# Transformer layers: differential attention, routed experts, adaLN modulation, latent attention, gated feed-forward

A Trainium2 kernel in raw Bass, and a series of changes to it. Each change is traced through the code, then its result is given.

The program fills five instruction queues (`PE`, `V`, `A`, `G`, `SP`). Each `op` returns a pair of semaphore and count, and later operations name such pairs as their waits. Weights pass through ring slots: `arrive` holds the token of a load and `release` hands the slot on. The eight PSUM banks `P[0]` to `P[7]` are guarded by `free[b]`, and `bank()` deals them out in rotation. Twelve adaLN blocks are multiplied by `ada`, copied to a row buffer `AD[k]`, then transposed and summed into `MOD` by `ada_cols`, partly during the projections and partly during the attention loop. Expert, latent-attention and feed-forward phases follow and reuse `TMP`, `TO`, `B1`, `B2` and `B3`, mostly under tokens of the same kind.

## The inputs

The reference program's inputs, by name, type and shape:

~~~text
x: float32 [1, 512, 1024]
g_attn: float32 [1, 1024]
w_in: float32 [1, 1024, 3072]
qn_g: float32 [1, 64]
kn_g: float32 [1, 64]
lam_q1: float32 [1, 64]
lam_k1: float32 [1, 64]
lam_q2: float32 [1, 64]
lam_k2: float32 [1, 64]
subln_g: float32 [1, 128]
sb_out_g: float32 [1, 64]
rel_bias: float32 [32, 4]
w_o: float32 [1, 1024, 1024]
g_ffn: float32 [1, 1024]
w_router_g: float32 [1, 1024, 4]
b_router_g: float32 [1, 4]
w_router_e: float32 [1, 1024, 32]
b_router_e: float32 [1, 32]
w1: float32 [1, 32, 1024, 512]
w3: float32 [1, 32, 1024, 512]
w2: float32 [1, 32, 512, 1024]
c_2: float32 [1, 1024]
ctx_2: float32 [1, 256, 1024]
c_ctx_2: float32 [1024]
w_ada_2: float32 [1, 1024, 6144]
b_ada_2: float32 [1, 6144]
g_pre_mix_2: float32 [1, 1024]
g_post_mix_2: float32 [1, 1024]
g_pre_ffn_2: float32 [1, 1024]
g_post_ffn_2: float32 [1, 1024]
w_in_2: float32 [1, 1024, 928]
g_q_a_2: float32 [1, 256]
w_q_b_2: float32 [1, 256, 768]
g_kv_a_2: float32 [1, 128]
w_kv_b_2: float32 [1, 128, 1024]
w_fourier_2: float32 [1, 4, 128, 128]
w_out_2: float32 [1, 1024, 1024]
w_gate_2: float32 [1, 1024, 2816]
w_up_2: float32 [1, 1024, 2816]
w_down_2: float32 [1, 2816, 1024]
~~~

## The kernel

This version passes the check below. Parts that the changes do not touch are left out, as marked.

~~~python
from contextlib import ExitStack
import numpy as np
import concourse.bass as bass
from concourse import mybir
F32 = mybir.dt.float32
F32R = mybir.dt.float32r
SBUF_BYTES = 229376
I32 = mybir.dt.int32
ALU = mybir.AluOpType
ACT = mybir.ActivationFunctionType
AX = mybir.AxisListType.X
EPS = 1e-6
NSLOT = 5
SLOT = 4096
CAP = 64
NE = 32
NOVF = 15
NTILE = NE + NOVF
NEG = -1e30
LN_EXP = 6
N_PARAM = 927
EARLY = 2
C_ID, C_BLK, C_ONE, C_NTRI, C_NONE, C_STRI, C_REV, C_IOTA, C_IE, C_THR, C_PERM, C_I99, C_THH, C_FOLD, C_END = (
    0, 128, 256, 384, 512, 640, 768, 896, 1024, 1056, 1064, 1192, 1200, 1208, 1272)
def flat(x):
    for y in x:
        if y is None:
            continue
        if isinstance(y, list):
            yield from flat(y)
        else:
            yield y
class Queue:
    def __init__(self, sem):
        self.sem, self.n, self.items = sem, 0, []
    def op(self, fn, *after):
        self.n += 1
        self.items.append((fn, list(flat(after)), self.sem, 1))
        return (self.sem, self.n)
    def dma(self, line, fn, *after):
        line.n += 16
        self.items.append((fn, list(flat(after)), line.sem, 16))
        return (line.sem, line.n)
    def raw(self, fn):
        self.items.append((fn, None, None, 0))
# ... lines 46 to 57 left out
    def __init__(self, sem):
        self.sem, self.n = sem, 0
def program(nc, I, out):
    ctx = ExitStack()
    with ctx:
        body(nc, ctx, I, out)
def body(nc, ctx, I, out):
    base, end = {}, [-(-(SBUF_BYTES - nc.sbuf_bytes_remaining) // 32) * 32]
    def sb(name, shape, dt=F32):
# ... lines 67 to 69 left out
        return nc.alloc_sbuf_tensor_at(name, shape, dt, offset=base[name])
    def again(name, shape, on, at=0):
        return nc.alloc_sbuf_tensor_at(name, shape, F32R, offset=base[on] + 4 * at)
    def sem(name):
        return ctx.enter_context(nc.semaphore(name))
    nline = [0]
    def line():
        nline[0] += 1
        return Line(sem(f"d{nline[0]}"))
    def DUMP(name, ap, *after):
        if DBG is None:
            return
        d = nc.dram_tensor("dbg_" + name, tuple(ap.shape), F32, kind="ExternalOutput").ap()
        l_ = line()
        DBG.append(name)
        G.dma(l_, lambda e: e.dma_start(d, ap), *after)
    PE, V, A, G, SP = (Queue(sem(n)) for n in ("pe", "dve", "act", "pool", "sp"))
    ring = sb("ring", [128, NSLOT, SLOT])
    X = sb("X", [128, 4, 1024])
# ... lines 89 to 91 left out
    TO = sb("TO", [128, 4096])
    TMP = sb("TMP", [128, 4096])
    CST = sb("CST", [128, C_END])
    PRM = sb("PRM", [128, N_PARAM + 320])
    LW = sb("LW", [128, 512])
    SMI = sb("SMI", [128, 12], I32)
    ps = ctx.enter_context(nc.psum_tensor("ps", [128, 8, 512], F32))
    psf = ps[:, :, :].rearrange("p b n -> p (b n)")
    P = [ps[:, b, :] for b in range(8)]
    free = [None] * 8
    ydram = nc.dram_tensor("yslots", (NTILE * CAP, 1024), F32, kind="Internal").ap()
    bdram = nc.dram_tensor("biasrow", (4, 640), F32, kind="Internal").ap()
# ... lines 104 to 117 left out
    def prm(n):
        at[0] += n
        assert at[0] <= N_PARAM + 320
        return PRM[:, at[0] - n:at[0]]
# ... lines 122 to 128 left out
    WR = prm(512).rearrange("p (c n) -> p c n", c=8)
    RB = prm(4)[0:32, :]
    assert at[0] == N_PARAM
    MOD = prm(96).rearrange("p (k r) -> p k r", r=2)
# ... lines 133 to 141 left out
    S = prm(8).rearrange("p (j t) -> p j t", j=2)
# ... lines 143 to 147 left out
    def kview(w, c0, c1):
        return w[:, c0:c1].rearrange("(c p) n -> p c n", p=128)
    def item(*parts):
        items.append(parts)
# ... lines 152 to 165 left out
    def slot_at(i, lo, hi):
        k = where[i]
        return ring[:, k, lo:hi] if k < NSLOT else (B3[:, 0:4096], B3[:, 4096:8192], TO)[k - NSLOT][:, lo:hi]
    def slot(i, n, cols, at=0):
        return slot_at(i, at, at + n * cols).rearrange("p (c n) -> p c n", c=n)
# ... lines 171 to 176 left out
    def release(i, tok):
        released[i] = tok
        more()
# ... lines 180 to 190 left out
    I_ADA = len(items)
    for b in range(12):
        item((0, 8, 512, kview(I["w_ada_2"][0], 512 * b, 512 * b + 512)))
    I_WO = len(items)
    for h in range(2):
        item((0, 8, 512, kview(I["w_o"][0], 512 * h, 512 * h + 512)))
    I_EXP = len(items)
# ... lines 198 to 206 left out
    I_OUT = len(items)
    for h in range(2):
        item((0, 8, 512, kview(I["w_out_2"][0], 512 * h, 512 * h + 512)))
    I_GU = len(items)
# ... lines 211 to 213 left out
    I_DN = len(items)
# ... lines 215 to 228 left out
    OHB = TMP[0:32, 3072:3712]
    tbias = A.dma(lb, lambda e: e.dma_start(OHB, I["OHB"]))
    def ln_exp_table():
        A.raw(lambda e: e.add_instruction(mybir.InstLoadActFuncSet(
            name=nc.get_next_instruction_name(), engine=e.engine, act_func_set_id=LN_EXP, ins=[], outs=[])))
    def rstd(dst, src, n, *after):
        t = A.op(lambda e: e.activation(dst, src, ACT.Ln, scale=1.0 / n, bias=epsc[0:src.shape[0], :]), *after, teps)
        return A.op(lambda e: e.activation(dst, dst, ACT.Exp, scale=-0.5), t)
    teps = V.op(lambda e: e.memset(epsc, EPS))
    ln_exp_table()
    def transposes(b, pieces, *after):
        def go(e):
            for o, s in pieces:
                last = e.transpose(o, s, ident[0:s.shape[0], 0:s.shape[0]])
            return last
        return PE.op(go, *after)
    def mms(seq, *after):
        def go(e):
            for o, l, r, st, sp in seq:
                last = e.matmul(o, l, r, start=st, stop=sp, skip_group_check=True)
            return last
        return PE.op(go, *after)
    def acc(o, pairs):
        n = len(pairs)
        return [(o, l, r, k == 0, k == n - 1) for k, (l, r) in enumerate(pairs)]
    def halves(high, low, src, *after):
        th = A.op(lambda e: e.activation(high, src, ACT.Copy), *after)
        return V.op(lambda e: e.tensor_tensor(low, src, high, ALU.subtract), th)
    def scaled_halves(high, low, src, scale, *after):
        th = A.op(lambda e: e.activation(high, src, ACT.Identity, scale=scale), *after)
        return V.op(lambda e: e.scalar_tensor_tensor(out=low, in0=src, scalar=scale, in1=high, op0=ALU.mult, op1=ALU.subtract), th)
    def three(o, lh, ll, rh, rl, first, last):
        return [(o, lh, rh, first, False), (o, lh, rl, False, False), (o, ll, rh, False, last)]
    nb = [0]
    def bank():
        nb[0] = (nb[0] + 1) % 8
        return nb[0]
    def row_stats(src, junk, after):
# ... lines 267 to 270 left out
        return res
    def rows_to_cols(src, dst, after, scale, bias=None):
        last = []
        for c in range(8):
# ... lines 275 to 287 left out
    def scale_rows(dst, src, t, *after):
        return [A.op(lambda e, k=k: e.activation(dst[:, k, :], src[:, k, :], ACT.Identity, scale=rs[:, k:k + 1]), t[k], *after) if k % 2 else
                V.op(lambda e, k=k: e.tensor_scalar(dst[:, k, :], src[:, k, :], rs[:, k:k + 1], None, ALU.mult), t[k], *after)
                for k in range(4)]
    def by_chunk(seq, chunks, *after):
        n = len(seq) // len(chunks)
        for c, tok in enumerate(chunks):
            t = mms(seq[n * c:n * c + n], tok, *after)
        return t
# ... lines 297 to 301 left out
    TBR = [TMP[:, a:a + 512] for a in (0, 512, 3072, 3584)]
# ... lines 303 to 315 left out
    HH, HL = (again(n, [128, 8, 512], o) for n, o in (("HH", "B23"), ("HL", "TO")))
# ... lines 317 to 320 left out
    QX = ring[:, 4, :].rearrange("p (s m n) -> p s m n", s=2, m=4)
    dq1, sq1 = QX[:, 0], QX[:, 1]
    tz = [G.op(lambda e, z=z: e.memset(z, 0.0)) for z in (dq[64:128], dq1[0:64], sq[64:128], sq1[0:64])]
    hold, hold_n = {}, [0]
    def col_norm(dst, src, b, n, ind, gain, after, gready, tmp=TMP[:, 1024:3072], nb=None):
        k = hold_n[0] = 1 - hold_n[0]
        w = src.shape[1]
        sqr, den = ((TO[:, 0:512], LW[:, 0:512]) if tmp is None else
                    (tmp[:, 1024 * k + 512 * j:1024 * k + 512 * j + w] for j in range(2)))
        t = A.op(lambda e: e.activation(sqr, src, ACT.Square), after, hold.get(k))
        b2 = bank() if nb is None else nb
        t = mms([(P[b2][:, 0:w], ind, sqr, True, True)], t, free[b2])
        t = A.op(lambda e: e.activation(den, P[b2][:, 0:w], ACT.Ln, scale=1.0 / n, bias=epsc), t, hold.get(k), teps)
        free[b2] = t
        t = A.op(lambda e: e.activation(den, den, ACT.Exp, scale=-0.5), t)
        dsts = dst if isinstance(dst, list) else [dst]
        w_ = 128 // len(dsts)
        for j, d in enumerate(dsts):
            r = slice(w_ * j, w_ * j + w_)
            t = V.op(lambda e, d=d, r=r: e.scalar_tensor_tensor(out=d[r], in0=src[r], scalar=gain[r], in1=den[r], op0=ALU.mult,
                                                                op1=ALU.mult), t, gready)
        hold[k] = t
        if b is not None:
            free[b] = t
        return t
    UH, UL = ([again(f"{n}{k}", [128, 1024], "ring", SLOT * 3 + 2048 * k + a) for k in range(2)] for n, a in (("UH", 0), ("UL", 1024)))
    free_u = [None, None]
    def split_u(bufs, n, src, *after):
        hi, lo = (w[n % 2][:, :].rearrange("p (c n) -> p c n", c=src.shape[1]) for w in bufs)
        return hi, lo, halves(hi, lo, src, free_u[n % 2], *after)
    def cols_done(name, m, b, t):
        if name == "sk":
            free[b] = V.op(lambda e: e.tensor_copy(sk[:, m, :], P[b]), t, tbr)
        elif name == "sq":
            for j, d in enumerate((sq, sq1)):
                r = slice(64 * j, 64 * j + 64)
                u = A.op(lambda e, d=d, r=r: e.activation(d[r, m, :], P[b][r, :], ACT.Copy, scale=0.125), t)
            free[b] = u
        else:
            col_norm([dq[:, m, :], dq1[:, m, :]] if name == "dq" else dk[:, m, :], P[b], b, 64, blk,
                     qg if name == "dq" else kg, t, tqg)
        ready[name].append(free[b])
# ... lines 363 to 374 left out
    for c in range(8):
# ... lines 376 to 378 left out
        t = transposes(b, [(P[b][:, 128 * k:128 * k + 128], xn[:, k, 128 * c:128 * c + 128]) for k in range(4)], tx, free[b], tcst)
        free[b] = scaled_halves(HH[:, c, :], HL[:, c, :], P[b], g_attn[:, c:c + 1], t, tprm)
        thT.append(free[b])
    CS = LW[:, 0:256].rearrange("p (k r) -> p k r", r=32)
    ce = small[:, 0:16].rearrange("p (k r) -> p k r", r=2)
    t = A.op(lambda e: e.activation(ce, cc, ACT.Exp, scale=-1.0), tprm)
    t = V.op(lambda e: e.tensor_scalar(ce, ce, 1.0, None, ALU.add), t)
    t = V.op(lambda e: e.reciprocal(ce, ce), t)
    t1 = V.op(lambda e: e.memset(CS, 0.0))
    tCS = V.op(lambda e: e.tensor_tensor(CS[:, :, 0:2], cc, ce, ALU.mult), t, t1)
    AD = [B1[:, 2048 + 512 * g:2560 + 512 * g] for g in range(3)] + [B2[:, 2048 + 512 * g:2560 + 512 * g] for g in range(3)]
    free_ad, tm, adb, adt = [None] * 6, [], {}, {}
    def ada_buffer(b):
        return b if b < EARLY else 3 + b % 3
    def ada(b, on, *after):
        w = slot(I_ADA + b, 8, 512)
        t = mms([(P[on][32 * (c % 4):32 * (c % 4) + 32, :], CS[:, c, :], w[:, c, :], c < 4, c >= 4) for c in range(8)],
                tCS, arrive[I_ADA + b], free[on])
        release(I_ADA + b, t)
        k = ada_buffer(b)
        def rows():
            free[on] = free_ad[k] = V.op(lambda e: e.tensor_copy(AD[k], P[on]), t, free_ad[k], *after)
        return rows
    def ada_cols(b, on):
        k = ada_buffer(b)
        t = transposes(on, [(P[on][:, 128 * j:128 * j + 128], AD[k][:, 128 * j:128 * j + 128]) for j in range(4)], free_ad[k], free[on])
        free_ad[k] = t
        v = P[on].rearrange("p (j g r) -> p j r g", j=4, g=4)[:, :, 0:2, :]
        m = MOD[:, 4 * b:4 * b + 4, :]
        free[on] = V.op(lambda e: e.tensor_reduce(m, v, AX, ALU.add), t)
        tm.append(V.op(lambda e: e.tensor_tensor(m, m, bada[:, 4 * b:4 * b + 4].unsqueeze(2).to_broadcast([128, 4, 2]), ALU.add),
                       free[on], tprm))
    later = None
    lz = line()
    early = {18: 0, 21: 1}
    for n in range(24):
        name, u = names[n // 4], n % 4
        if 4 <= n < 4 + NOVF:
            tzero = A.dma(lz, lambda e, n=n: e.dma_start(
                ydram[CAP * (NE + n - 4):CAP * (NE + n - 3), :].rearrange("p (m n) -> p m n", m=2), dq[64:128, 0:2, :]), tz)
        hi, lo, t = ahead
        if name[1] != "v":
            b = bank()
            t = by_chunk([x for c in range(8) for x in three(P[b], hi[:, c, :], lo[:, c, :], HH[:, c, :], HL[:, c, :], c == 0, c == 7)],
                         thT if n == 0 else [thT], t, free[b])
        else:
            if u == 0:
                vb = [bank() for _ in range(4)]
            t = mms([x for k in range(4) for c in range(2) for x in three(
                P[vb[k]], HH[:, 2 * u + c, 128 * k:128 * k + 128], HL[:, 2 * u + c, 128 * k:128 * k + 128], hi[:, c, :], lo[:, c, :],
                u == 0 and c == 0, u == 3 and c == 1)], thT, t, [free[b] for b in vb] if u == 0 else None)
        free_u[n % 2] = t
        if n - 1 in early:
            ada_cols(early[n - 1], bank())
        if n < 23:
            ahead = proj_unit(n + 1)
        if later:
            cols_done(*later)
        later = (name, u, b, t) if name[1] != "v" else None
        if n in early:
            ada(early[n], bank(), thT)()
        if name[1] == "v" and u == 3:
            dst = dv if name == "dv" else sv
            for k, b in enumerate(vb):
                free[b] = A.op(lambda e, b=b, k=k, dst=dst: e.activation(dst[:, k, :], P[b], ACT.Copy), t, free_ad[0:3])
                ready[name].append(free[b])
    tproj = t
    TB = TO[:, 0:2048].rearrange("p (h n) -> p h n", h=4)
    OD = TO[:, 2048:4096].rearrange("p (t n) -> p t n", t=4)
    tTB = []
    for h in range(4):
        b = bank()
        t2 = mms([(P[b], rev, TBR[h], True, True)], tTBR, free[b], tcst)
        free[b] = V.op(lambda e, h=h, b=b: e.tensor_copy(TB[:, h, :], P[b]), t2)
        tTB.append(free[b])
    tTB.append(V.op(lambda e: e.memset(TB[0:64, :, 448:512], NEG), tTB))
    lj = LW[:, 256:320]
    tl = []
    for j in range(2):
        tl.append(V.op(lambda e, j=j: e.tensor_tensor_reduce(
            lj, lam[:, 128 * j:128 * j + 64], lam[:, 128 * j + 64:128 * j + 128], 1.0, 0.0,
            ALU.mult, ALU.add, lt[:, j:j + 1]), tprm, tl))
    t = A.op(lambda e: e.activation(lt[:, 2:4], lt[:, 0:2], ACT.Exp), tl)
    t = V.op(lambda e: e.tensor_tensor(nlam, lt[:, 3:4], lt[:, 2:3], ALU.subtract), t)
    tlam = V.op(lambda e: e.tensor_scalar(nlam, nlam, -0.2, None, ALU.add), t)
    tslg = V.op(lambda e: e.tensor_scalar(slg, slg, 0.8, None, ALU.mult), tprm)
    E = [[TMP[:, 1024 * k + 512 * j:1024 * k + 512 * j + 512] for j in range(2)] for k in range(3)]
    WT = [TMP[:, 3072 + 512 * k:3584 + 512 * k] for k in range(2)]
# ... lines 467 to 469 left out
    def da_scores(i):
        qt, h = q_items[i]
        W = 128 * qt + 128
        k, p = i % 3, 2 * (i % 2)
        t = mms([(P[p + j][:, 0:W], (dq, dq1)[j][:, h, 128 * qt:128 * qt + 128], dk[:, h, 0:W], True, True) for j in range(2)],
                ready["dq"], ready["dk"], free[p], free[p + 1])
        m2, n2 = mx[:, 2 * k:2 * k + 2], nm[:, 2 * k:2 * k + 2]
        tj = []
        for j in range(2):
            u = V.op(lambda e, j=j: e.tensor_tensor_reduce(
                E[k][j][:, 0:W], P[p + j][:, 0:W], TB[:, h, 512 - W:512], 1.0, -3e38, ALU.add, ALU.max, m2[:, j:j + 1]),
                t, tTB, free_e[k], tl)
            free[p + j] = u
            tj.append(u)
        u = V.op(lambda e: e.tensor_scalar(n2, m2, -1.0, None, ALU.mult), tj)
        negm[i] = u
    def da_exp(i):
        qt, h = q_items[i]
        W = 128 * qt + 128
# ... lines 489 to 492 left out
    def da_norm(i):
        qt, h = q_items[i]
        W = 128 * qt + 128
        k = i % 3
        z2, r2 = zz[:, 2 * k:2 * k + 2], rz[:, 2 * k:2 * k + 2]
        u = V.op(lambda e: e.reciprocal(r2, z2), expd[i])
        u1 = V.op(lambda e: e.tensor_scalar(r2[:, 1:2], r2[:, 1:2], nlam, None, ALU.mult), u, tlam)
        u2 = V.op(lambda e: e.tensor_scalar(E[k][0][:, 0:W], E[k][0][:, 0:W], r2[:, 0:1], None, ALU.mult), u)
        wdone[i] = V.op(lambda e: e.scalar_tensor_tensor(out=E[k][0][:, 0:W], in0=E[k][1][:, 0:W], scalar=r2[:, 1:2],
                                                         in1=E[k][0][:, 0:W], op0=ALU.mult, op1=ALU.add), u1, u2)
    def da_turn(i):
        qt, h = q_items[i]
        W = 128 * qt + 128
# ... lines 506 to 508 left out
        free_e[k] = t
        free[4] = A.op(lambda e: e.activation(WT[w][:, 0:W], P[4][:, 0:W], ACT.Copy), t, free_wt[w])
    def da_out(i):
        qt, h = q_items[i]
        w, b = i % 2, 6 + qt % 2
        t = mms(acc(P[b][:, 128 * h:128 * h + 128],
                    [(WT[w][:, 128 * c:128 * c + 128], dv[:, c, 128 * h:128 * h + 128]) for c in range(qt + 1)]),
                free[4], free[b] if h == 0 else None, ready["dv"])
        free_wt[w] = t
        if h == 3:
            free[b] = A.op(lambda e: e.activation(OD[:, qt, :], P[b], ACT.Copy), t)
            odone.append(free[b])
    turns = list(range(10))
    for i in range(18):
        if i < 16:
            da_scores(i)
# ... lines 525 to 528 left out
        if 1 <= i < 17:
            da_norm(i - 1)
        if i in turns:
            rows = ada(EARLY + turns.index(i), 5, tTB)
        if i - 1 in turns:
            ada_cols(EARLY + turns.index(i - 1), 4)
        if i in turns:
            rows()
        if i >= 2:
            da_out(i - 2)
    t = V.op(lambda e: e.tensor_scalar(Am, MOD[:, 8:16, :], 1.0, None, ALU.add), tm)
    tmod = [V.op(lambda e: e.tensor_tensor(Am, Am, g_pre.unsqueeze(2).to_broadcast([128, 8, 2]), ALU.mult), t)]
    t = V.op(lambda e: e.tensor_scalar(Af, MOD[:, 32:40, 0], 1.0, None, ALU.add), tm)
    tmod.append(V.op(lambda e: e.tensor_tensor(Af, Af, g_pref, ALU.mult), t))
    tmod.append(V.op(lambda e: e.tensor_tensor(GPm, MOD[:, 16:24, 0], g_post, ALU.mult), tm))
    tmod.append(V.op(lambda e: e.tensor_tensor(GPf, MOD[:, 40:48, 0], g_postf, ALU.mult), tm))
    oT = B2.rearrange("p (c n) -> p c n", c=8)
    LP = [TMP[:, 1280 * k:1280 * k + 1280] for k in range(2)]
    AE = [TMP[:, 2560:3840], B2[:, 0:1280], ring[:, 3, 2560:3840]]
    LH = [again("LH0", [128, 1280], "ring", SLOT * 3), again("LH1", [128, 1280], "B1")]
    LL = [again("LL0", [128, 1280], "ring", SLOT * 3 + 1280), again("LL1", [128, 1280], "TO", 512)]
    TRI = again("TRI", [128, 256], "ring", SLOT * 3 + 3840)
    ntr, nor = TRI[:, 0:128], TRI[:, 128:256]
    off = [0, 512, 896, 1152]
    grp = [(0, 512), (512, 896), (896, 1280)]
    after_da = [odone, tmod, wdone[15], free_e, free_wt, tproj]
    free_lp, free_ae, free_lh = [after_da] * 2, [after_da] * 3, [after_da] * 2
    ttri = V.op(lambda e: e.tensor_copy(TRI[:, :], CST[:, C_NTRI:C_NTRI + 256]), after_da)
# ... lines 557 to 571 left out
    def place(i, c):
        b = 3 * (i % 2) + min(c, 2)
        lo = 256 if c == 3 else 0
        return P[b][:, lo:lo + 512 - 128 * c]
    blocks = [[0], [1], [2, 3]]
    def select(d, t):
        return G.op(lambda e: e.affine_select(out=d, in_=d, compare_op=ALU.is_gt, fill=0.0, base=0,
                                              pattern=[[1, 128]], channel_multiplier=-1), t)
# ... lines 580 to 625 left out
    def sb_norm(m):
        hold.update({0: list(sb_hold), 1: list(sb_hold)})
        sbn.append(col_norm(oT[:, 4 + m, :], oT[:, 4 + m, :], None, 64, blk, sbg, sbout[m], tprm, None, 6 + m % 2))
        sb_hold.append(sbn[-1])
    toT = [None] * 8
    OH_, OL_ = (again(n, [128, 8, 512], "B23", 4096 + 4096 * k) for k, n in enumerate(("OH", "OL")))
    VH, VL = ([again(f"{n}{k}", [128, 1024], "B1", 2048 * k + a) for k in range(2)] for n, a in (("VH", 0), ("VL", 1024)))
# ... lines 633 to 702 left out
    D = TMP[:, 0:3584]
# ... lines 704 to 714 left out
    def v(fn, *after):
        return V.op(fn, (V.sem, V.n), *after)
    def tt(o, a, b, op, *after):
        return v(lambda e: e.tensor_tensor(o, a, b, op), *after)
# ... lines 719 to 722 left out
    def red(o, a, op):
        return v(lambda e: e.tensor_reduce(o, a, AX, op))
    def bc(a, n):
        return a.unsqueeze(len(a.shape)).to_broadcast(list(a.shape) + [n])
    def mid(a, n):
        return a.unsqueeze(1).to_broadcast([a.shape[0], n, a.shape[1]])
    b = bank()
    LT = TMP[:, 3584:4096]
# ... lines 731 to 736 left out
    L = tmp(4, 36)
# ... lines 738 to 762 left out
    MM = tmp(2, 4, 32)
    for j, oh in enumerate((oh1, oh2)):
        tt(MM[:, j].rearrange("p t (g n) -> p t g n", g=4), oh.unsqueeze(2).to_broadcast([128, 4, 4, 8]), bc(goh, 8), ALU.mult)
    MS = tmp(4, 32)
# ... lines 767 to 781 left out
    def each(a):
        return a.unsqueeze(1).unsqueeze(1).to_broadcast([128, 2, 4, 32])
# ... lines 784 to 817 left out
    SI = SMI[:, 0:8].rearrange("p (j t) -> p j t", j=2)
# ... lines 819 to 822 left out
    OH = [B2[:, 512 * k:512 * k + 512].rearrange("p (t n) -> p t n", t=4) for k in range(2)]
    OHX = B2[:, 1024:1536].rearrange("p (t n) -> p t n", t=4)
    XT = [B2[:, 1536 + 1024 * k:2560 + 1024 * k].rearrange("p (c n) -> p c n", c=8) for k in range(2)]
    SL = TMP[0:64, 0:512]
    HG = [TMP[0:64, 512 + 512 * k:1024 + 512 * k] for k in range(2)]
    HT = [TMP[:, 1536 + 256 * k:1792 + 256 * k].rearrange("p (f n) -> p f n", f=4) for k in range(2)]
    YS = [TMP[:, 2048 + 512 * k:2560 + 512 * k] for k in range(2)]
# ... lines 830 to 842 left out
    def gather(p):
        t = onehots(p)
        k = p % 2
        ts_ = []
        for n in range(2):
            seq = []
            for q in range(4):
                c = 4 * n + q
                seq += acc(P[n][:, 128 * q:128 * q + 128], [(xn[:, i, 128 * c:128 * c + 128], OH[k][:, i, :]) for i in range(4)])
            u = mms(seq, t, txn, free[n])
            free_oh[k] = u
            free[n] = V.op(lambda e, n=n: e.tensor_tensor(
                XT[k][:, 4 * n:4 * n + 4, :], P[n].rearrange("p (c n) -> p c n", c=4), bc(g_ffn[:, 4 * n:4 * n + 4], 128), ALU.mult),
                u, free_xt[k])
            ts_.append(free[n])
        xtok[p] = ts_
    hgt = {}
    def up(e_):
        p, q, k = e_ // 2, e_ % 2, e_ % 2
        i = I_EXP + 3 * e_
        w1, w3 = slot(i, 8, 512), slot(i + 1, 8, 512)
        b = 2 + k
        seq = []
        for c in range(8):
            x = XT[p % 2][:, c, 64 * q:64 * q + 64]
            seq.append((P[b][64:128, :], x, w1[:, c, :], c == 0, c == 7))
            seq.append((P[b][0:64, :], x, w3[:, c, :], c == 0, c == 7))
        t = mms(seq, xtok[p], arrive[i], arrive[i + 1], free[b])
        release(i, t)
        release(i + 1, t)
        free_xt[p % 2] = t
        u = A.op(lambda e: e.activation(SL, P[b][64:128, :], ACT.Silu), t, hgt.get(e_ - 1), start)
        free[b] = V.op(lambda e: e.tensor_tensor(HG[k], P[b][0:64, :], SL, ALU.mult), u, free_hg[k])
        hgt[e_] = free[b]
    def turn(e_):
        k = e_ % 2
        t = transposes(4, [(P[4][:, 64 * f:64 * f + 64], HG[k][:, 128 * f:128 * f + 128]) for f in range(4)], hgt[e_], free[4])
        free_hg[k] = [t, hgt[e_]]
        free[4] = V.op(lambda e: e.tensor_copy(HT[k], P[4][:, 0:256].rearrange("p (f n) -> p f n", f=4)), t, free_ht[k])
    def down(e_):
        k = e_ % 2
        i = I_EXP + 3 * e_ + 2
        w2 = slot(i, 4, 1024)
        b = 6 + k
        seq = []
        for f in range(4):
            for h in range(2):
                seq.append((P[b][64 * h:64 * h + 64, :], HT[k][:, f, :], w2[:, f, 512 * h:512 * h + 512], f == 0, f == 3))
        t = mms(seq, free[4], arrive[i], free[b])
        free_ht[k] = t
        release(i, t)
        free[b] = A.op(lambda e: e.activation(YS[k], P[b], ACT.Copy), t, free_ys[k], start)
        for h in range(2):
            free_ys[k] = A.dma(yline[k], lambda e, h=h: e.dma_start(
                ydram[CAP * e_:CAP * e_ + CAP, 512 * h:512 * h + 512], YS[k][64 * h:64 * h + 64, :]), free[b])
    hcT = TO[:, 0:2048].rearrange("p (c n) -> p c n", c=8)
    crows = TO[:, 2048:4096].rearrange("p (t n) -> p t n", t=2)
    tcs, thc = [], []
    def context():
        ln_exp_table()
        st, rt, u = sso[:, 0:2], rso[:, 0:2], [tcx, start]
        for k in range(2):
            u.append(A.op(lambda e, k=k: e.activation(TMP[:, 3072:4096], crows[:, k, :], ACT.Square, accum_out=st[:, k:k + 1]), u))
        t = rstd(rt, st, 1024, u)
        t = [V.op(lambda e, k=k: e.tensor_scalar(crows[:, k, :], crows[:, k, :], rt[:, k:k + 1], None, ALU.mult), t) for k in range(2)]
        tcs.extend(t)
    def context_cols(c):
        u = transposes(5, [(P[5][:, 256 * d + 128 * k:256 * d + 128 * k + 128], crows[:, k, 128 * (c + d):128 * (c + d) + 128])
                           for d in range(2) for k in range(2)], tcs, free[5])
        for d in range(2):
            free[5] = V.op(lambda e, d=d: e.tensor_scalar(
                hcT[:, c + d, :], P[5][:, 256 * d:256 * d + 256], Am[:, c + d, 1:2], MOD[:, c + d, 1:2], ALU.mult, ALU.add), u, tmod)
        thc.append(free[5])
    gather(0)
    for e_ in range(NE + 1):
        if e_ == 25:
            gone = released[max(j for j in range(len(items)) if where[j] == NSLOT + 2)]
            tcx = SP.dma(line(), lambda e: e.dma_start(crows, I["ctx_2"][0].rearrange("(t p) n -> p t n", p=128)), gone)
        if e_ == 27:
            context()
        if e_ < NE:
            if e_ == NE - 1:
                turn(e_ - 1)
            up(e_)
        if e_ in (28, 29):
            context_cols(4 * (e_ - 28))
        if e_ >= 1:
            if e_ < NE - 1 or e_ == NE:
                turn(e_ - 1)
            down(e_ - 1)
        if e_ in (28, 29):
            context_cols(4 * (e_ - 28) + 2)
        if e_ % 2 == 1 and e_ + 1 < NE:
            gather(e_ // 2 + 1)
    ydone = [free_ys[0], free_ys[1]]
    i1, iw, i0 = I_IN2, I_IN2 + 1, I_IN2 + 2
    W1, W0 = slot(i1, 8, 416), slot(i0, 8, 512)
    WQ = slot(iw, 2, 768)
    WKV = slot_at(iw, 1536, 2560)
    WF = slot(iw, 4, 128, 2560)
    QB = [ring[0:96, 3, 512 * h:512 * h + 512] for h in range(8)]
    KB = [ring[0:96, 4, 768 * h:768 * h + 768] for h in range(5)] + [TO[0:96, 1024 + 768 * h:1792 + 768 * h] for h in range(3)]
    KR = KB[0][64:96, :]
    KVc = ring[:, 4, 3840:4096]
    kraw_c, kraw = TO[:, 3328:3584], TO[:, 3584:4096]
    tK = []
    def turned_keys(b, src):
        return [(P[b][32 * (c % 4):32 * (c % 4) + 32, 0:src.shape[2]], W1[:, c, 384:416], src[:, c, :], c < 4, c >= 4)
                for c in range(8)]
    def keys(m, lo, hi, src, *after):
        b = bank()
        t = mms([(P[b][:, 0:hi - lo], WKV[:, 128 * m:128 * m + 128], src, True, True)], *after, free[b])
        fr = []
        for j in range(2):
            d, sr = KB[2 * m + j][0:64, lo:hi], P[b][64 * j:64 * j + 64, 0:hi - lo]
            fr.append(A.op(lambda e, d=d, sr=sr: e.activation(d, sr, ACT.Copy), t) if j else V.op(lambda e, d=d, sr=sr: e.tensor_copy(d, sr), t))
        free[b] = fr
        tK.extend(fr)
    ln_exp_table()
    bx0, bx1, bx2 = bank(), bank(), bank()
    t0 = mms(acc(P[bx0][:, 0:256], [(W1[:, c, 256:384], hcT[:, c, :]) for c in range(8)]), thc, arrive[i1], free[bx0])
    t1 = mms(turned_keys(bx1, hcT), free[bx1])
    t = A.op(lambda e, bx0=bx0: e.activation(LW[:, 0:256], P[bx0][:, 0:256], ACT.Square), t0)
    free[bx1] = u = V.op(lambda e, bx1=bx1: e.tensor_copy(kraw_c, P[bx1][:, 0:256]), t1)
    t = mms([(P[bx2][:, 0:256], ones, LW[:, 0:256], True, True)], t, free[bx2])
    u = mms([(P[bx1][64:96, 0:256], fold, kraw_c, True, True)], u)
    t = free[bx2] = A.op(lambda e, bx2=bx2: e.activation(LW[:, 256:512], P[bx2][:, 0:256], ACT.Ln, scale=1.0 / 128, bias=epsc), t)
    t = A.op(lambda e: e.activation(LW[:, 256:512], LW[:, 256:512], ACT.Exp, scale=-0.5), t)
    tkvc = free[bx0] = V.op(lambda e, bx0=bx0: e.scalar_tensor_tensor(
        out=KVc, in0=P[bx0][:, 0:256], scalar=kvg, in1=LW[:, 256:512], op0=ALU.mult, op1=ALU.mult), t, tprm)
    tkr = [V.op(lambda e, bx1=bx1: e.tensor_copy(KR[:, 0:256], P[bx1][64:96, 0:256]), u)]
    free[bx1] = tkr[0]
    for m in range(4):
        keys(m, 0, 256, KVc, tkvc, arrive[iw])
    tctx = [tkr, tK[:]]
    goV, goP, goA, lV, lP, lA, lW1, lW3, lW2, lY = (sem(f"loop{n}") for n in range(10))
    WX1, WX3 = (B[:, 0:4096].rearrange("p (c n) -> p c n", c=8) for B in (B3, B2))
    WX2 = ring[:, 3, :].rearrange("p (c n) -> p c n", c=4)
    OX = [TMP[:, 256 * j:256 * j + 256].rearrange("p (t n) -> p t n", t=4) for j in range(2)]
    XX = TMP[:, 512:1024].rearrange("p (c n) -> p c n", c=8)
    SX, HX, YX = TMP[0:64, 1024:1536], TMP[0:64, 1536:2048], TMP[:, 2304:2816]
    TX = TMP[:, 2048:2304].rearrange("p (f n) -> p f n", f=4)
# ... lines 985 to 1063 left out
    def act_pass(e):
# ... lines 1065 to 1068 left out
        e.wait_ge(lP, 4)
        e.activation(YX, P[6], ACT.Copy).then_inc(lA, 1)
    lVc = sem("loopchain")
    for q, step in ((SP, sp_pass), (V, v_pass), (PE, pe_pass), (A, act_pass)):
# ... lines 1073 to 1075 left out
    GB = [B3[:, 1024 * k:1024 * k + 1024] for k in range(8)]
# ... lines 1077 to 1081 left out
    DR = [B2[:, 128 * k:128 * k + 128] for k in range(4)]
    thT = [[] for _ in range(8)]
    def turned_rows(k, banks, t):
        for c in range(8):
            b = banks[c // 4]
            o, d = P[b][:, 128 * (c % 4):128 * (c % 4) + 128], hT[:, c, 128 * k:128 * k + 128]
            sca, bia = Am[:, c, 0:1], MOD[:, c, 0:1]
            if c >= 4:
                u = A.op(lambda e, o=o, d=d, sca=sca, bia=bia: e.activation(d, o, ACT.Identity, scale=sca, bias=bia), t[c // 4])
            else:
                u = V.op(lambda e, o=o, d=d, sca=sca, bia=bia: e.tensor_scalar(d, o, sca, bia, ALU.mult, ALU.add), t[c // 4])
            thT[c].append(u)
            free[b] = u
    later = []
    for k in range(4):
        for j in range(2):
            n = 2 * k + j
            t = G.dma(gl[n], lambda e, n=n, k=k, j=j: e.indirect_dma_start(
                out=GB[n], out_offset=None, in_=ydram,
                in_offset=bass.IndirectOffsetOnAxis(ap=SI[:, j, k:k + 1], axis=0)), ydone, tSI, tgate)
            txo[k] = V.op(lambda e, n=n, k=k, j=j: e.scalar_tensor_tensor(
                out=X[:, k, :], in0=GB[n], scalar=gate[:, j, k:k + 1], in1=X[:, k, :], op0=ALU.mult, op1=ALU.add),
                t, txo[k], txn)
        u = A.op(lambda e, k=k: e.activation(jc, X[:, k, :], ACT.Square, accum_out=ss[:, k:k + 1]), txo[k], ydone, free_ht, txn)
        u = rstd(rs[:, k:k + 1], ss[:, k:k + 1], 1024, u)
        u = A.op(lambda e, k=k: e.activation(DR[k], ident, ACT.Identity, scale=rs[:, k:k + 1]), u)
        banks = [bank(), bank()]
        later.append((k, banks, [mms([(P[banks[h]][:, 128 * q:128 * q + 128], X[:, k, 512 * h + 128 * q:512 * h + 128 * q + 128], DR[k],
                                 True, True) for q in range(4)], u, tmod, free[banks[h]]) for h in range(2)]))
        if k >= 2:
            turned_rows(*later.pop(0))
    for tile in later:
        turned_rows(*tile)
    DUMP("x2", X[:, :, :], txo)
    later_than.append(txo)
    held.clear()
    more()
    later_than.clear()
    FT, FC = B3[:, 0:4096].rearrange("p (t n) -> p t n", t=4), B3[:, 4096:4352]
    Vv = B3[:, 4352:7424].rearrange("p (t n) -> p t n", t=6)
    KV = B3[:, 7424:7936]
    lf = line()
    SP.dma(lf, lambda e: e.dma_start(FT, I["FT"].rearrange("(t p) n -> p t n", p=128)), txo)
    tft = SP.dma(lf, lambda e: e.dma_start(FC, I["FC"]))
    catT = B2.rearrange("p (c n) -> p c n", c=8)
    RC, RSn = TMP[:, 3072:3584], TMP[:, 3584:4096]
    lr = line()
    tro = SP.dma(lr, lambda e: e.dma_start(TMP[:, 3072:4096], I["ROPE"]), ydone, free_ht)
    hold.clear()
    hold.update({0: [thc, ydone], 1: [thc, ydone]})
    qa = TO[:, 0:1024].rearrange("p (m n) -> p m n", m=2)
    sq0, sq1, den = TMP[:, 0:512], TMP[:, 512:1024], TMP[:, 0:512]
    bq, u = [], []
    for m in range(2):
        b = bank()
        bq.append(b)
        t = by_chunk(acc(P[b], [(W1[:, c, 128 * m:128 * m + 128], hT[:, c, :]) for c in range(8)]), [thT] if m else thT,
                     arrive[i1], free[b])
        u.append(A.op(lambda e, m=m, b=b: e.activation((sq0, sq1)[m], P[b], ACT.Square), t, thT))
    bl1, bl0 = bank(), bank()
    latent = acc(P[bl0], [(W1[:, c, 256:384], hT[:, c, :]) for c in range(8)])
    mms(latent[:4], thT, free[bl0])
    b = bank()
    t = mms([(P[b], ones, sq0, True, False), (P[b], ones, sq1, False, True)], u, free[b])
    t = free[b] = A.op(lambda e, b=b: e.activation(den, P[b], ACT.Ln, scale=1.0 / 256, bias=epsc), t)
    t = A.op(lambda e: e.activation(den, den, ACT.Exp, scale=-0.5), t)
    tqa = []
    for m in range(2):
        free[bq[m]] = V.op(lambda e, m=m: e.scalar_tensor_tensor(
            out=qa[:, m, :], in0=P[bq[m]], scalar=qag[:, m:m + 1], in1=den, op0=ALU.mult, op1=ALU.mult), t, tctx, tprm)
        tqa.append(free[bq[m]])
    tl0 = mms(latent[4:])
    tl1 = mms(turned_keys(bl1, hT), free[bl1])
    release(i1, tl1)
    RT = LW[:, 0:512]
    wv = WKV[:, 512:1024]
    tV, tQ = [], []
    def queries(m, *on):
        b = bank()
        t = mms(acc(P[b], [(WQ[:, c, 128 * m:128 * m + 128], qa[:, c, :]) for c in range(2)]), tqa, arrive[iw], free[b])
        done = []
        for j, q in enumerate(on):
            d, sr = QB[2 * m + j][0:64, :], P[b][64 * j:64 * j + 64, :]
            done.append(V.op(lambda e, d=d, sr=sr: e.tensor_copy(d, sr), t) if q is V else
                        A.op(lambda e, d=d, sr=sr: e.activation(d, sr, ACT.Copy), t))
        free[b] = done
        tQ.extend(done)
    def positions(g):
        b = bank()
        t = mms(acc(P[b], [(WQ[:, c, 512 + 128 * g:640 + 128 * g], qa[:, c, :]) for c in range(2)]), tqa, arrive[iw], free[b])
        t = A.op(lambda e: e.activation(xr, P[b], ACT.Copy), t, tQ)
        u = V.op(lambda e: e.tensor_tensor(ur, P[b], RC, ALU.mult), t, tQ, tro)
        free[b] = [t, u]
        return t, u
    def turned(g, t, u):
        b = bank()
        t = mms([(P[b], perm, xr, True, True)], t, free[b])
        free[b] = V.op(lambda e: e.tensor_tensor(RT, P[b], RSn, ALU.mult), t, tQ, tkr)
        for h in range(4):
            r = slice(32 * h, 32 * h + 32)
            tQ.append(V.op(lambda e, h=4 * g + h, r=r: e.tensor_tensor(QB[h][64:96, :], ur[r], RT[r], ALU.add), u, free[b]))
    def values(k):
        b = bank()
        src = KVc[:, 128 * k:128 * k + 128] if k < 2 else KV[:, 128 * k - 256:128 * k - 128]
        t = mms([(P[b], src, wv, True, True)], tkvc if k < 2 else tkv, arrive[iw], free[b])
        free[b] = A.op(lambda e: e.activation(Vv[:, k, :], P[b], ACT.Copy), t, txo)
        tV.append(free[b])
    xr, ur = TMP[:, 0:512], TMP[:, 512:1024]
    u = free[bl1] = A.op(lambda e: e.activation(kraw, P[bl1], ACT.Copy), tl1)
    queries(0, V, V)
    tkv = [col_norm(KV, P[bl0], bl0, 128, ones, kvg, tl0, [tprm, txo])]
    queries(1, V, V)
    by0, by1 = bank(), bank()
    t0 = mms([(P[by0][64:96, :], fold_t, kraw, True, True)], u, free[by0])
    t1 = mms([(P[by1][64:96, :], fold, kraw, True, True)], free[by1])
    u = free[by0] = V.op(lambda e: e.tensor_tensor(RT[64:96], P[by0][64:96, :], RSn[64:96], ALU.mult), t0, tro, tctx)
    t = free[by1] = V.op(lambda e: e.tensor_tensor(KR[:, 256:768], P[by1][64:96, :], RC[64:96], ALU.mult), t1)
    tkr.append(V.op(lambda e: e.tensor_tensor(KR[:, 256:768], KR[:, 256:768], RT[64:96], ALU.add), u, t))
    p = positions(0)
    queries(2, A, A)
    values(0)
    turned(0, *p)
    values(1)
    p = positions(1)
    for k in range(2, 5):
        values(k)
    turned(1, *p)
    values(5)
    queries(3, A, V)
    for m in range(4):
        keys(m, 256, 768, KV, tkv)
    for h in range(1, 8):
        tK.append(G.op(lambda e, h=h: e.tensor_copy(KB[h][64:96, :], KR), tkr, thc, tqa))
    gpm = TO[:, 0:1024]
    gpf = TMP[:, 3072:4096]
    DG = [B2[:, 2048 + 512 * n:2560 + 512 * n] for n in range(4)]
    tdg = [V.op(lambda e, n=n, g=g: e.tensor_tensor(
        DG[n].rearrange("p (k n) -> p k n", k=4), mid(ident, 4), bc(g[:, 4 * (n % 2):4 * (n % 2) + 4], 128), ALU.mult),
        tmod, (PE.sem, PE.n)) for n, g in enumerate((GPm, GPm, GPf, GPf))]
    def spread(n):
        b = bank()
        t = mms([(P[b], ones, DG[n], True, True)], tdg[n], free[b])
        d = (gpm, gpf)[n // 2][:, 512 * (n % 2):512 * (n % 2) + 512]
        free[b] = V.op(lambda e: e.tensor_copy(d, P[b]), t, tQ, tK, tqa)
        tsp.append(free[b])
    tsp = []
    tcat = []
    ffree = [tqa, tQ]
    UT = [TMP[:, 0:512], TMP[:, 2048:2560]]
    AG, FS = TMP[:, 512:1536].rearrange("p (t n) -> p t n", t=4), TMP[:, 1536:2048]
# ... lines 1232 to 1266 left out
    PT = [B[:, 0:3072].rearrange("p (k n) -> p k n", k=6) for B in (B1, B3)]
# ... lines 1268 to 1308 left out
    WO = [slot(I_OUT + h, 8, 512) for h in range(2)]
# ... lines 1310 to 1335 left out
    XH, XL = (again(n, [128, 8, 512], "ring", SLOT * k) for n, k in (("XH", 3), ("XL", 4)))
    WH = [again(f"WH{k}", [128, 2048], o, 0) for k, o in enumerate(("B1", "TO"))]
    WL = [again(f"WL{k}", [128, 2048], o, 2048) for k, o in enumerate(("B1", "TO"))]
# ... lines 1339 to 1358 left out
    def split_rows(f):
        x = f % 8
        return halves(XH[:, x, :], XL[:, x, :], aT[:, f, :], taT[f], xused[x])
# ... lines 1362 to 1377 left out
    HF = [TMP[:, 1024 + 512 * k:1536 + 512 * k] for k in range(4)]
# ... lines 1379 to 1396 left out
    SG = HF[2:]
# ... lines 1398 to 1414 left out
    rows = [split_rows(f) for f in range(4)]
    def down(f, k, w, q, after):
        x, (_, wh, wl, tw) = f % 8, w
        seq = [y for h in range(2) for y in three(
            P[2 * k + h], XH[:, x, 128 * k:128 * k + 128], XL[:, x, 128 * k:128 * k + 128],
            wh[:, q, 512 * h:512 * h + 512], wl[:, q, 512 * h:512 * h + 512], f == 0, f == 21)]
        return mms(seq, tw, rows[f], after)
# ... lines 1422 to 1446 left out
DBG = None
def constants():
# ... lines 1449 to 1466 left out
    c[:, C_FOLD:C_FOLD + 32] = np.tile(np.eye(32), (4, 1))
    c[:, C_FOLD + 32:C_FOLD + 64] = np.tile(c[0:32, C_PERM:C_PERM + 32], (4, 1))
# ... lines 1469 to 1485 left out
    return {"CST": c, "OHB": ohb, "FC": fc, "FT": ft, "ROPE": np.tile(rope, (4, 1))}
_INS = ["x", "w_in", "w_o", "w1", "w3", "w2", "ctx_2", "w_ada_2", "w_in_2", "w_q_b_2", "w_kv_b_2", "w_fourier_2", "w_out_2",
        "w_gate_2", "w_up_2", "w_down_2"]
def packed(a):
    def cols(v):
        return v.reshape(-1, 128).T
    def twice(v):
        return np.concatenate([v.reshape(-1), v.reshape(-1)])[:, None]
    def every(*vs):
        v = np.concatenate([v.reshape(-1) for v in vs])
        return np.broadcast_to(v[None, :], (128, v.size))
# ... lines 1497 to 1507 left out
def parted(a, w):
    h = a.reshape(a.shape[0], a.shape[1], 8, -1)
    return np.ascontiguousarray(np.concatenate([h[..., :w].reshape(*a.shape[:2], -1), h[..., w:].reshape(*a.shape[:2], -1)], axis=2))
def kernel(**inputs):
# ... lines 1512 to 1520 left out
    for n, a in given.items():
        arrays[f"in_{n}"] = a
        I[n] = nc.dram_tensor(f"in_{n}", a.shape, mybir.dt.from_np(a.dtype), kind="ExternalInput").ap()
    out = nc.dram_tensor("out_0", (1, 512, 1024), F32, kind="ExternalOutput").ap()
# ... lines 1525 to 1528 left out
~~~

## The check

Each version is built for the chip and then run in the instruction-level simulator with its race detector on. The run must end, and the outputs must be finite and agree with the reference within bounds. A version can fail by a data race (a PSUM bank conflict among them), a semaphore race, a deadlock, NaN or inf, wrong values, a read of memory that it has not written, or a refusal by the build. The simulator fills memory that was never written with NaN and refuses most reads of bytes that still belong to an earlier tile.

## Change 1, to the kernel above

This one passes the check and is taken as given; some later changes start from it.

~~~diff
--- before.py
+++ after.py
@@ -19,7 +19,7 @@
 NEG = -1e30
 LN_EXP = 6
 N_PARAM = 927
-EARLY = 2
+EARLY = 3
 C_ID, C_BLK, C_ONE, C_NTRI, C_NONE, C_STRI, C_REV, C_IOTA, C_IE, C_THR, C_PERM, C_I99, C_THH, C_FOLD, C_END = (
     0, 128, 256, 384, 512, 640, 768, 896, 1024, 1056, 1064, 1192, 1200, 1208, 1272)
 def flat(x):
@@ -396,9 +396,7 @@
                 tCS, arrive[I_ADA + b], free[on])
         release(I_ADA + b, t)
         k = ada_buffer(b)
-        def rows():
-            free[on] = free_ad[k] = V.op(lambda e: e.tensor_copy(AD[k], P[on]), t, free_ad[k], *after)
-        return rows
+        free[on] = free_ad[k] = V.op(lambda e: e.tensor_copy(AD[k], P[on]), t, free_ad[k], *after)
     def ada_cols(b, on):
         k = ada_buffer(b)
         t = transposes(on, [(P[on][:, 128 * j:128 * j + 128], AD[k][:, 128 * j:128 * j + 128]) for j in range(4)], free_ad[k], free[on])
@@ -410,7 +408,7 @@
                        free[on], tprm))
     later = None
     lz = line()
-    early = {18: 0, 21: 1}
+    early = {18: 0, 21: 1, 22: 2}
     for n in range(24):
         name, u = names[n // 4], n % 4
         if 4 <= n < 4 + NOVF:
@@ -436,7 +434,7 @@
             cols_done(*later)
         later = (name, u, b, t) if name[1] != "v" else None
         if n in early:
-            ada(early[n], bank(), thT)()
+            ada(early[n], bank(), thT)
         if name[1] == "v" and u == 3:
             dst = dv if name == "dv" else sv
             for k, b in enumerate(vb):
@@ -518,7 +516,7 @@
         if h == 3:
             free[b] = A.op(lambda e: e.activation(OD[:, qt, :], P[b], ACT.Copy), t)
             odone.append(free[b])
-    turns = list(range(10))
+    turns = [0,1,2,3,4,5,6,7,9]
     for i in range(18):
         if i < 16:
             da_scores(i)
@@ -529,11 +527,9 @@
         if 1 <= i < 17:
             da_norm(i - 1)
         if i in turns:
-            rows = ada(EARLY + turns.index(i), 5, tTB)
+            ada(EARLY + turns.index(i), 5, tTB)
         if i - 1 in turns:
-            ada_cols(EARLY + turns.index(i - 1), 4)
-        if i in turns:
-            rows()
+            ada_cols(EARLY + turns.index(i - 1), 5)
         if i >= 2:
             da_out(i - 2)
     t = V.op(lambda e: e.tensor_scalar(Am, MOD[:, 8:16, :], 1.0, None, ALU.add), tm)
~~~

## Change 2, on top of change 1

~~~diff
--- before.py
+++ after.py
@@ -516,7 +516,7 @@
         if h == 3:
             free[b] = A.op(lambda e: e.activation(OD[:, qt, :], P[b], ACT.Copy), t)
             odone.append(free[b])
-    turns = [0,1,2,3,4,5,6,7,9]
+    turns = list(range(9))
     for i in range(18):
         if i < 16:
             da_scores(i)
@@ -1102,12 +1102,9 @@
         u = rstd(rs[:, k:k + 1], ss[:, k:k + 1], 1024, u)
         u = A.op(lambda e, k=k: e.activation(DR[k], ident, ACT.Identity, scale=rs[:, k:k + 1]), u)
         banks = [bank(), bank()]
-        later.append((k, banks, [mms([(P[banks[h]][:, 128 * q:128 * q + 128], X[:, k, 512 * h + 128 * q:512 * h + 128 * q + 128], DR[k],
-                                 True, True) for q in range(4)], u, tmod, free[banks[h]]) for h in range(2)]))
-        if k >= 2:
-            turned_rows(*later.pop(0))
-    for tile in later:
-        turned_rows(*tile)
+        later = k, banks, [mms([(P[banks[h]][:, 128 * q:128 * q + 128], X[:, k, 512 * h + 128 * q:512 * h + 128 * q + 128], DR[k],
+                                 True, True) for q in range(4)], u, tmod, free[banks[h]]) for h in range(2)]
+    turned_rows(*later)
     DUMP("x2", X[:, :, :], txo)
     later_than.append(txo)
     held.clear()
@@ -1134,9 +1131,6 @@
         t = by_chunk(acc(P[b], [(W1[:, c, 128 * m:128 * m + 128], hT[:, c, :]) for c in range(8)]), [thT] if m else thT,
                      arrive[i1], free[b])
         u.append(A.op(lambda e, m=m, b=b: e.activation((sq0, sq1)[m], P[b], ACT.Square), t, thT))
-    bl1, bl0 = bank(), bank()
-    latent = acc(P[bl0], [(W1[:, c, 256:384], hT[:, c, :]) for c in range(8)])
-    mms(latent[:4], thT, free[bl0])
     b = bank()
     t = mms([(P[b], ones, sq0, True, False), (P[b], ones, sq1, False, True)], u, free[b])
     t = free[b] = A.op(lambda e, b=b: e.activation(den, P[b], ACT.Ln, scale=1.0 / 256, bias=epsc), t)
@@ -1146,64 +1140,46 @@
         free[bq[m]] = V.op(lambda e, m=m: e.scalar_tensor_tensor(
             out=qa[:, m, :], in0=P[bq[m]], scalar=qag[:, m:m + 1], in1=den, op0=ALU.mult, op1=ALU.mult), t, tctx, tprm)
         tqa.append(free[bq[m]])
-    tl0 = mms(latent[4:])
+    bl0, bl1 = bank(), bank()
+    tl0 = mms(acc(P[bl0], [(W1[:, c, 256:384], hT[:, c, :]) for c in range(8)]), thT, free[bl0])
     tl1 = mms(turned_keys(bl1, hT), free[bl1])
     release(i1, tl1)
+    u = free[bl1] = A.op(lambda e: e.activation(kraw, P[bl1], ACT.Copy), tl1)
+    tkv = [col_norm(KV, P[bl0], bl0, 128, ones, kvg, tl0, [tprm, txo])]
     RT = LW[:, 0:512]
+    by0, by1 = bank(), bank()
+    t0 = mms([(P[by0][64:96, :], fold_t, kraw, True, True)], u, free[by0])
+    t1 = mms([(P[by1][64:96, :], fold, kraw, True, True)], free[by1])
+    u = free[by0] = V.op(lambda e, by0=by0: e.tensor_tensor(RT[64:96], P[by0][64:96, :], RSn[64:96], ALU.mult), t0, tro, tctx)
+    t = free[by1] = V.op(lambda e, by1=by1: e.tensor_tensor(KR[:, 256:768], P[by1][64:96, :], RC[64:96], ALU.mult), t1)
+    tkr.append(V.op(lambda e: e.tensor_tensor(KR[:, 256:768], KR[:, 256:768], RT[64:96], ALU.add), u, t))
+    tV = []
     wv = WKV[:, 512:1024]
-    tV, tQ = [], []
-    def queries(m, *on):
+    for k in range(6):
         b = bank()
-        t = mms(acc(P[b], [(WQ[:, c, 128 * m:128 * m + 128], qa[:, c, :]) for c in range(2)]), tqa, arrive[iw], free[b])
-        done = []
-        for j, q in enumerate(on):
-            d, sr = QB[2 * m + j][0:64, :], P[b][64 * j:64 * j + 64, :]
-            done.append(V.op(lambda e, d=d, sr=sr: e.tensor_copy(d, sr), t) if q is V else
-                        A.op(lambda e, d=d, sr=sr: e.activation(d, sr, ACT.Copy), t))
-        free[b] = done
-        tQ.extend(done)
-    def positions(g):
+        t = mms([(P[b], KVc[:, 128 * k:128 * k + 128] if k < 2 else KV[:, 128 * k - 256:128 * k - 128], wv, True, True)], tkvc if k < 2 else tkv, arrive[iw], free[b])
+        free[b] = A.op(lambda e, b=b, k=k: e.activation(Vv[:, k, :], P[b], ACT.Copy), t, txo)
+        tV.append(free[b])
+    tQ = []
+    for g in range(2):
         b = bank()
         t = mms(acc(P[b], [(WQ[:, c, 512 + 128 * g:640 + 128 * g], qa[:, c, :]) for c in range(2)]), tqa, arrive[iw], free[b])
-        t = A.op(lambda e: e.activation(xr, P[b], ACT.Copy), t, tQ)
-        u = V.op(lambda e: e.tensor_tensor(ur, P[b], RC, ALU.mult), t, tQ, tro)
+        xr, ur = TMP[:, 1536:2048], TMP[:, 2048:2560]
+        t = A.op(lambda e, b=b: e.activation(xr, P[b], ACT.Copy), t, tQ, tkv)
+        u = V.op(lambda e, b=b: e.tensor_tensor(ur, P[b], RC, ALU.mult), t, tQ, tro, tkv)
         free[b] = [t, u]
-        return t, u
-    def turned(g, t, u):
         b = bank()
         t = mms([(P[b], perm, xr, True, True)], t, free[b])
-        free[b] = V.op(lambda e: e.tensor_tensor(RT, P[b], RSn, ALU.mult), t, tQ, tkr)
+        free[b] = V.op(lambda e, b=b: e.tensor_tensor(RT, P[b], RSn, ALU.mult), t, tQ, tkr)
         for h in range(4):
             r = slice(32 * h, 32 * h + 32)
             tQ.append(V.op(lambda e, h=4 * g + h, r=r: e.tensor_tensor(QB[h][64:96, :], ur[r], RT[r], ALU.add), u, free[b]))
-    def values(k):
+    for m in range(4):
         b = bank()
-        src = KVc[:, 128 * k:128 * k + 128] if k < 2 else KV[:, 128 * k - 256:128 * k - 128]
-        t = mms([(P[b], src, wv, True, True)], tkvc if k < 2 else tkv, arrive[iw], free[b])
-        free[b] = A.op(lambda e: e.activation(Vv[:, k, :], P[b], ACT.Copy), t, txo)
-        tV.append(free[b])
-    xr, ur = TMP[:, 0:512], TMP[:, 512:1024]
-    u = free[bl1] = A.op(lambda e: e.activation(kraw, P[bl1], ACT.Copy), tl1)
-    queries(0, V, V)
-    tkv = [col_norm(KV, P[bl0], bl0, 128, ones, kvg, tl0, [tprm, txo])]
-    queries(1, V, V)
-    by0, by1 = bank(), bank()
-    t0 = mms([(P[by0][64:96, :], fold_t, kraw, True, True)], u, free[by0])
-    t1 = mms([(P[by1][64:96, :], fold, kraw, True, True)], free[by1])
-    u = free[by0] = V.op(lambda e: e.tensor_tensor(RT[64:96], P[by0][64:96, :], RSn[64:96], ALU.mult), t0, tro, tctx)
-    t = free[by1] = V.op(lambda e: e.tensor_tensor(KR[:, 256:768], P[by1][64:96, :], RC[64:96], ALU.mult), t1)
-    tkr.append(V.op(lambda e: e.tensor_tensor(KR[:, 256:768], KR[:, 256:768], RT[64:96], ALU.add), u, t))
-    p = positions(0)
-    queries(2, A, A)
-    values(0)
-    turned(0, *p)
-    values(1)
-    p = positions(1)
-    for k in range(2, 5):
-        values(k)
-    turned(1, *p)
-    values(5)
-    queries(3, A, V)
+        t = mms(acc(P[b], [(WQ[:, c, 128 * m:128 * m + 128], qa[:, c, :]) for c in range(2)]), tqa, free[b])
+        for j in range(2):
+            free[b] = A.op(lambda e, b=b, m=m, j=j: e.activation(QB[2 * m + j][0:64, :], P[b][64 * j:64 * j + 64, :], ACT.Copy), t)
+            tQ.append(free[b])
     for m in range(4):
         keys(m, 256, 768, KV, tkv)
     for h in range(1, 8):
~~~

The change makes `turns` consecutive, reduces the `turned_rows` calls to one after the tile loop, and reorders the latent, key, value and query work into plain loops with `xr` and `ur` moved within `TMP`. Two things are to be checked: whether all four row tiles of `hT` are written before the products read them, and whether `xr` and `ur` wait for the `col_norm` scratch they overlap.

`turned_rows(k, banks, t)` writes tile k alone: its destination is `hT[:, c, 128 * k:128 * k + 128]`. Inside the loop over k, `later` is now rebound to one tuple on each trip, and `turned_rows(*later)` stands after the loop. It is called once, with k = 3. The calls for tiles 0, 1 and 2 are gone; their products remain in six PSUM banks, and columns 0 to 383 of `hT` keep older contents.

Each `thT[c]` holds one token, for tile 3, so the waits on `thT` are met. The products with `W1` then read `hT[:, c, :]`, all 512 columns. Queries, latents and rotary keys of 384 of the 512 rows are computed from stale data, which makes the output wrong.

`xr` is `TMP[:, 1536:2048]` and `ur` is `TMP[:, 2048:2560]`. They overlap the `den` of half 0 and the `sqr` of half 1 in the `col_norm` scratch `TMP[:, 1024:3072]`. The copy to `xr` and the product into `ur` both wait for `tkv`, the token of the vector operation that ends `col_norm`. That place holds; the missing tiles decide.

Verdict: it gives wrong values.

Result: the version gave wrong values.

~~~text
output 0 (1, 512, 1024): relative error 7.296e-01 (under 2e-2 is asked for); farthest at (0, 290, 419): 17.341346740722656 for -40.18860626220703
~~~

## Change 3, on top of change 1

~~~diff
--- before.py
+++ after.py
@@ -516,7 +516,7 @@
         if h == 3:
             free[b] = A.op(lambda e: e.activation(OD[:, qt, :], P[b], ACT.Copy), t)
             odone.append(free[b])
-    turns = [0,1,2,3,4,5,6,7,9]
+    turns = list(range(9))
     for i in range(18):
         if i < 16:
             da_scores(i)
~~~

The change moves the last adaLN turn of the attention loop from step 9 to step 8, so that `turns` holds nine consecutive steps. Two things are to be checked: whether bank 5 is handed between `ada` and the previous block's `ada_cols` by complete `free[5]` tokens, and whether each `AD[k]` is transposed before the block that reuses it is copied in.

At step 8 `ada` now takes block 11 on bank 5. Its matmuls wait for `free[5]`, which is the `tensor_reduce` of block 9 from step 7. One `tensor_copy` reads all of `P[5]` and becomes the new token. `ada_cols` of block 10 follows in the same step; its transposes wait for that copy, and one `tensor_reduce` covers its reads. At step 9 the transposes of block 11 wait for that reduction. Every token stands for the only reader of the bank at that moment, which meets the per-bank guard that the Trainium skill asks for in "PSUM — Partial Sum Buffer".

`ada_buffer` gives k = 3 + b % 3 for blocks 3 to 11. Block b is copied at step b - 3 and transposed at step b - 2, where `free_ad[k]` becomes the transposes' token. The next user of the buffer, block b + 3, copies at step b and waits for `free_ad[k]`. Block 11 reuses `AD[5]` at step 8, after block 8 was transposed at step 6. All nine blocks append to `tm` by step 9, inside the 18 steps, and `Am` waits for `tm`.

Verdict: it passes the check.

Result: the version passed the check.

## Change 4, to the kernel above

~~~diff
--- before.py
+++ after.py
@@ -19,7 +19,7 @@
 NEG = -1e30
 LN_EXP = 6
 N_PARAM = 927
-EARLY = 2
+EARLY = 3
 C_ID, C_BLK, C_ONE, C_NTRI, C_NONE, C_STRI, C_REV, C_IOTA, C_IE, C_THR, C_PERM, C_I99, C_THH, C_FOLD, C_END = (
     0, 128, 256, 384, 512, 640, 768, 896, 1024, 1056, 1064, 1192, 1200, 1208, 1272)
 def flat(x):
@@ -410,7 +410,7 @@
                        free[on], tprm))
     later = None
     lz = line()
-    early = {18: 0, 21: 1}
+    early = {18: 0, 21: 1, 22: 2}
     for n in range(24):
         name, u = names[n // 4], n % 4
         if 4 <= n < 4 + NOVF:
@@ -436,7 +436,7 @@
             cols_done(*later)
         later = (name, u, b, t) if name[1] != "v" else None
         if n in early:
-            ada(early[n], bank(), thT)()
+            ada(early[n], bank(), thT)
         if name[1] == "v" and u == 3:
             dst = dv if name == "dv" else sv
             for k, b in enumerate(vb):
@@ -518,7 +518,7 @@
         if h == 3:
             free[b] = A.op(lambda e: e.activation(OD[:, qt, :], P[b], ACT.Copy), t)
             odone.append(free[b])
-    turns = list(range(10))
+    turns = [0,1,2,3,4,5,6,7,9]
     for i in range(18):
         if i < 16:
             da_scores(i)
~~~

The change raises `EARLY` to 3, adds a third early adaLN block at projection unit 22, drops the trailing call on the value `ada` returns there, and lists nine `turns`. Two things are to be checked: whether `AD[0]` to `AD[2]` are written from their banks before `ada_cols` transposes them, and whether blocks `EARLY` to 11 each get one `ada` and one `ada_cols` from `turns`.

`ada` ends with `return rows`, and the copy `e.tensor_copy(AD[k], P[on])` is appended only when that closure is called. The projection loop now holds `ada(early[n], bank(), thT)` without the call. At units 18, 21 and 22 the matmuls of blocks 0, 1 and 2 go into their banks, but the closures are dropped. `AD[0]` to `AD[2]`, columns 2048 to 3583 of `B1`, keep earlier contents. One unit later `ada_cols` transposes them; `free_ad[k]` is still `None`, so nothing is waited for there. The sums put into `MOD[:, 0:12, :]` come from those stale columns and not from the adaLN products.

In the attention loop `rows = ada(EARLY + turns.index(i), 5, tTB)` is followed by `rows()`. The nine entries of `turns` give blocks 3 to 11, each with one `ada`, one copy and one `ada_cols` at the next step, the last at step 10. That place holds.

`MOD[:, 0:8, :]` is the shift that `turned_rows` adds, and columns 8 to 11 enter `Am`. The second layer's input rows are shifted and scaled by wrong numbers, and so the output is wrong.

Verdict: it gives wrong values.

Result: the version gave wrong values.

~~~text
output 0 (1, 512, 1024): relative error 7.535e-01 (under 2e-2 is asked for); farthest at (0, 301, 419): -20.18255043029785 for 39.945804595947266
~~~
